# A change to a kernel

A Trainium2 kernel in raw Bass. Each change is traced through the code before it is run; then its result is given, and at the end why.

## The inputs

From the reference program:

~~~python
D_MODEL = 1024
BATCH = 1
SEQ = 512
DEPTH = 2
DEC_BATCH = 8
DEC_SEQ = 4
PAST_LEN = 1024
PAGE_SIZE = 128
N_ATTN_LAYERS = (DEPTH + 1) // 2
N_CONV_LAYERS = DEPTH // 2
A_WIDTH = D_MODEL // 2
HD_A = 64
H_A = A_WIDTH // (2 * HD_A)
DK_A = 2 * HD_A
DV_A = 2 * HD_A
B_WIDTH = D_MODEL - A_WIDTH
CONV_B_WIDTH = 31
C_WIDTH = D_MODEL
CONV_C_WIDTH = 3
IN_EVEN = 3 * A_WIDTH + 2 * B_WIDTH
N_GROUPS = 4
EXPERTS_PER_GROUP = 8
N_EXPERTS = N_GROUPS * EXPERTS_PER_GROUP
TOP_K_IN_GROUP = 2
F_EXPERT = 512
MOE_BLOCK = 128
Q_BLOCK = 128
ALIBI_MAX = 8.0
EPS = 1e-6
NEG_BIG = -1e30
kernel_name = 'hybrid_diffattn_conformer_shortconv_hmoe_step'
~~~

The reference program's inputs, by name, type and shape:

~~~text
x_prompt: float32 [1, 512, 1024]
x_sample: float32 [8, 4, 1024]
cache_k: float32 [1, 80, 128, 4, 128]
cache_v: float32 [1, 80, 128, 4, 128]
state_conv_b: float32 [1, 8, 30, 512]
state_conv_c: float32 [1, 8, 2, 1024]
page_table: int32 [8, 8]
c_prompt: float32 [1, 1024]
c_sample: float32 [8, 1024]
norm_mix_g: float32 [2, 1024]
norm_ffn_g: float32 [2, 1024]
w_ada: float32 [2, 1024, 6144]
b_ada: float32 [2, 6144]
w_in_a: float32 [1, 1024, 2560]
q_norm_g: float32 [1, 2, 64]
k_norm_g: float32 [1, 2, 64]
lam_q1: float32 [1, 64]
lam_k1: float32 [1, 64]
lam_q2: float32 [1, 64]
lam_k2: float32 [1, 64]
subln_g: float32 [1, 128]
convb_w: float32 [1, 31, 1, 512]
convb_b: float32 [1, 512]
convb_ln_g: float32 [1, 512]
convb_ln_b: float32 [1, 512]
w_out_a: float32 [1, 1024, 1024]
w_in_c: float32 [1, 1024, 3072]
convc_w: float32 [1, 3, 1, 1024]
w_out_c: float32 [1, 1024, 1024]
w_group: float32 [2, 1024, 4]
b_group: float32 [2, 4]
w_router: float32 [2, 1024, 32]
b_router: float32 [2, 32]
w_gate_up: float32 [2, 32, 1024, 1024]
w_down: float32 [2, 32, 512, 1024]
~~~

## The kernel

This version passes the check below. Parts that the changes do not touch are left out, as marked.

~~~python
from contextlib import ExitStack
import numpy as np
import concourse.bass as bass
from concourse import mybir
F32 = mybir.dt.float32
I32 = mybir.dt.int32
ALU = mybir.AluOpType
ACT = mybir.ActivationFunctionType
AX = mybir.AxisListType.X
P = 128
D = 1024
KD = D // P
TP, NSEQ, TS = 512, 8, 4
NS = NSEQ * TS
T = TP + NS
NT = TP // P + 1
LS = NT - 1
H, HD = 4, 64
PAST, PAGE = 1024, 128
NPG = PAST // PAGE
BW = 31
# ... lines 22 to 34 stand in the diff
NR = E + G
MODS = 6
SLOT = 4096
NSLOT = 6
NRING = 9
C_ID, C_ONE, C_UP, C_I32, C_I32M, C_GRPM, C_I32N, C_ROW, C_FAR, C_PASS, C_EPS, C_SUM, NC = (
# ... lines 41 to 43 left out
def constants():
    c = np.zeros((P, NC), np.float32)
    p = np.arange(P)
    turn = np.arange(E)
# ... lines 48 to 50 left out
    c[:, C_I32:C_I32 + E] = np.arange(E)
    c[:, C_I32M:C_I32M + E] = np.arange(E) - 99
    c[:, C_GRPM:C_GRPM + E] = np.arange(E) // EG - 99
# ... lines 54 to 60 stand in the diff
    return c
def slot_numbers():
    return np.tile(np.arange(NB * CAP, dtype=np.float32), (P, 1))
# ... lines 64 to 68 left out
def sample_bias():
# ... lines 70 to 75 left out
    for g in range(2):
        dist = t[:, None] - (key % TS)[None, :]
        new.append(np.where((key[None, :] // TS == 4 * g + b[:, None]) & (dist >= 0), slope[:, None] * dist, -BIG))
    to = np.arange(64)
    own = (to // 16 == b[:, None]) & (to // 4 % 4 == h[:, None]) & (to % 4 == t[:, None])
# ... lines 81 to 107 stand in the diff
            return ctx.enter_context(nc.sbuf_tensor(name, shape, dt))
        def sem(name):
            return ctx.enter_context(nc.semaphore(name))
        ring = sb("ring", [P, NSLOT, SLOT])
        X = sb("X", [P, NT, D])
        M_ = sb("M", [P, M_W + W_N])
# ... lines 114 to 116 left out
        C = sb("C", [P, NC])
        modT = sb("modT", [P, 2 * MODS * KD, 9])
        scT = sb("scT", [P, 4, KD, 9])
# ... lines 120 to 131 left out
        ps = ctx.enter_context(nc.psum_tensor("ps", [P, 8, 512], F32))
        x_dram = nc.dram_tensor("x_rows", (XR, D), F32).ap()
        ident, ones, upper = C[:, C_ID:C_ID + P], C[:, C_ONE:C_ONE + P], C[:, C_UP:C_UP + P]
# ... lines 135 to 141 left out
        def w(at, *dims, rows=P, of=W, base=0):
            v = of[0:rows, base + at:base + at + int(np.prod(dims))]
            if len(dims) == 1:
                return v
            n = "abcd"[:len(dims)]
            return v.rearrange(f"p ({' '.join(n)}) -> p {' '.join(n)}", **dict(zip(n, dims)))
# ... lines 148 to 157 left out
        KT = hflat[:, H * T:2 * H * T].rearrange("p (h t) -> p h t", h=H)
        sq = hflat[:, 2 * H * T:2 * H * T + 512]
        zT = hflat[:, 0:KD * T].rearrange("p (c t) -> p c t", c=KD)
# ... lines 161 to 168 stand in the diff
            return ring[:, s, :] if s < NSLOT else M_[:, M_SLOT[s - NSLOT]:M_SLOT[s - NSLOT] + SLOT]
        tflat = hT[:, :, :].rearrange("p c t -> p (c t)")
        in_turn = (LS,) + tuple(range(LS))
# ... lines 172 to 179 left out
        def store_rows(eng, at, y, done_sem, parts=2):
            r, n = P // parts, D // parts
            for z in range(parts):
                eng.dma_start(x_dram[at, n * z:n * z + n], y[r * z:r * z + r, :]).then_inc(done_sem, 16)
# ... lines 184 to 191 left out
        def mod(l, m):
            return modT[:, MODS * KD * l + KD * m:MODS * KD * l + KD * m + KD, :]
        slot_in = [sem(f"slot_in{s}") for s in range(NRING)]
        v_in = [sem(f"v_in{j}") for j in range(2)]
        phase_end = sem("phase_end")
        S = {n: sem(n) for n in (
# ... lines 198 to 202 left out
            "on_sq on_mm on_root on_ok ln_mm ln_x ln_sq ln_root ln_n out_dma "
            "bch_mm cg_ok z_ok vs_in vs_tr vs_ok vo_tr vo_ok dve carried rows_set pad_set c_in misc_in route_in").split()}
# ... lines 205 to 221 stand in the diff
            return steps.index((c, k)) + 1
        order_v = (0, 1, 2, 3, 4, 6, 7, 5)
# ... lines 224 to 232 left out
        base_in = [in0, in1]
        def linker(eng, name):
            n = [0]
            def link(ins):
                n[0] += 1
                ins.then_inc(S[name], 1)
                eng.wait_ge(S[name], n[0])
            return link
        def meet(eng, k):
            eng.drain().then_inc(phase_end, 1)
# ... lines 243 to 250 stand in the diff
                with eng.Fori(0, ways[0]) as i:
                    at = first + i * int(np.prod(ways[1:]))
                    with eng.If(passes > at):
# ... lines 254 to 257 left out
                    eng.nop()
            with eng.If(passes > 1):
                before = eng.value_load(tab[l][0:1, 1, bass.ds(e, 1)], min_val=0, max_val=XTRA - 1)
# ... lines 261 to 275 stand in the diff
        @block.sync
        def _(sp):
            def load(s, src):
                sp.dma_start(ring[:, s, :].rearrange("p (k n) -> p k n", k=KD), src).then_inc(slot_in[s], 16)
# ... lines 280 to 286 left out
            for s, col in enumerate((3, 4, 0, 1, 2)):
                if s >= 2:
                    sp.wait_ge(S["ada_mm"], s - 1)
                load(s, wina[:, :, 512 * col:512 * col + 512])
            sp.wait_ge(S["ada_mm"], ADA0)
# ... lines 292 to 306 left out
            sp.wait_ge(S["u_mm"], 4)
            cache(0, 0, ck)
            cache(1, 1, ck)
            for n in range(ADA0 + 1, ADA):
                if n < ADA0 + 4:
                    sp.wait_ge(S["tok_mm"], NT * (n - ADA0))
                else:
                    sp.wait_ge(S["ada_mm"], n - 3)
                ada_load(n)
            sp.wait_ge(S["ada_mm"], ADA - 3)
            load(5, wouta[:, :, 0:512])
            sp.wait_ge(S["ada_mm"], ADA)
            load(4, wouta[:, :, 512:1024])
            for n in range(2, NSEQ):
                sp.wait_ge(S["sp_kt"], 8 * (n - 1))
                cache(n % 2, n, ck)
            for n in (6, 7):
# ... lines 324 to 330 stand in the diff
                    sp.dma_start(slot(3 * j + k).rearrange("p (k n) -> p k n", k=4), src).then_inc(
                        slot_in[3 * j + k], 16)
                for s in range(NSLOT):
                    if l == 0 and s < 4:
                        sp.wait_ge(S["sp_ov"], (6, 7, 5, 8)[s])
                    elif l == 0:
                        layer_wait(sp, 0, "wo_mm", NT if s == 5 else 2 * NT)
                    elif s < 2:
                        layer_wait(sp, 1, "wo_mm", NT * (s + 1))
                    else:
                        sp.wait_ge(S["bch_mm"], 4 * (s // 3 + 1))
# ... lines 342 to 351 stand in the diff
                        sp.wait_ge(M[name], done(l, n))
                        part(e, i % 3, k)
                with sp.Fori(0, 2) as q:
# ... lines 355 to 358 left out
            def slots_done(l, n):
                for k, name in enumerate(("g0_mm", "gu_mm", "down_mm")):
                    sp.wait_ge(M[name], done(l, n))
# ... lines 362 to 364 left out
            for j in range(2):
                if j:
                    for i in range(NT):
                        sp.wait_ge(y_in[i], 32)
# ... lines 369 to 377 left out
        def _(pe):
            mm, tr = nc.tensor.matmul, nc.tensor.transpose
# ... lines 380 to 383 left out
            pe.sem_inc(F["products"], 4)
# ... lines 385 to 430 left out
            def norm_transposes(l):
# ... lines 432 to 439 left out
                for c in range(KD):
                    x = tr(ps[:, 4, NS * c:NS * c + NS], Hb[0:NS, LS, P * c:P * c + P], ident[0:NS, 0:NS])
# ... lines 442 to 459 stand in the diff
                    for i in range(NT):
                        u = n * NT + i
                        if i == LS - 1:
# ... lines 463 to 474 left out
            pe.wait_ge(slot_in[0], 16)
            pe.wait_ge(slot_in[1], 16)
# ... lines 477 to 702 left out
            mm(ps[:, 4, 0:H * NS], ones, sq[:, 0:H * NS], start=True, stop=True).then_inc(S["on_mm"], 1)
# ... lines 704 to 710 stand in the diff
            def ffn(l, k0):
                layer_wait(pe, l, "wo_mul", 2 * NT)
                def logits(i):
                    layer_wait(pe, l, "ev2a", min(2 * i + 2, 2 * LS + 1))
# ... lines 715 to 721 left out
                for i in range(LS):
                    layer_wait(pe, l, "h_ok", i + 1)
# ... lines 724 to 731 left out
                layer_wait(pe, l, "h_ok", NT)
# ... lines 733 to 735 left out
                logits(LS - 1)
                logits(LS)
                layer_wait(pe, l, "r_ok", 1)
# ... lines 739 to 843 stand in the diff
            h_spreads(1)
# ... lines 845 to 865 left out
            for c in range(KD):
                if c >= 2:
                    pe.wait_ge(S["z_ok"], c - 1)
                for s in range(3):
                    r = 3 * (c // 4) + s
                    if c % 4 == 0:
                        pe.wait_ge(slot_in[r], in0[r] + in_layer[r] + 16)
# ... lines 873 to 886 left out
            for c in range(KD):
                tr(ps[0:2, c // 4, P * (c % 4):P * (c % 4) + P], vK[:, c, :], ident)
# ... lines 889 to 895 stand in the diff
        @block.scalar
        def _(act):
            fn = nc.scalar.activation
            def copy(out, src, **k):
                return fn(out, src, ACT.Copy, **k)
            def ld(dst, src, name="params_in"):
# ... lines 902 to 909 stand in the diff
            ld(C[:, :], a["consts"], "c_in")
            act.dma_start(X[:, 0:4, :], a["x_prompt"][0].rearrange("(i p) d -> p i d", p=P)).then_inc(S["x_in"], 16)
            act.dma_start(X[0:NS, LS, :], a["x_sample"].rearrange("s t d -> (s t) d")).then_inc(S["x_in"], 16)
# ... lines 913 to 922 left out
            fn(W[0:9, W_C:W_C + D], W[0:9, W_C:W_C + D], ACT.Silu).then_inc(S["c_ev"], 1)
            act.wait_ge(S["c_tr"], 1)
            copy(cT[:, :, 0:9], bank(7, KD, 9)).then_inc(S["c_ev"], 1)
# ... lines 926 to 969 left out
            def gates(l, name, to=w(W_G, D), to_s=w(W_GS, D, rows=NS), b=4):
                layer_wait(act, l, name + "_mm", 1)
                for z in range(2):
                    copy(to[:, 512 * z:512 * z + 512], ps[:, b + z, :]).then_inc(L[name + "_ev"], 1)
                    copy(to_s[:, 512 * z:512 * z + 512], ps[0:NS, b + 2 + z, :]).then_inc(L[name + "_ev"], 1)
# ... lines 975 to 1125 left out
            fn(sq[:, 0:H * NS].rearrange("p (h t) -> p h t", h=H), hT[:, 0:H, TP:T], ACT.Square).then_inc(S["on_sq"], 1)
            act.wait_ge(S["on_mm"], H + 1)
            root(w(W_RN, H * NS), ps[:, 4, 0:H * NS], 2 * HD).then_inc(S["on_root"], 1)
            h_rows(0)
# ... lines 1130 to 1137 stand in the diff
                    r = rows(i)
                    layer_wait(act, l, "wo_add", NT + i + 1)
                    fn(w(W_SC, D, rows=r), X[0:r, i, :], ACT.Square, accum_out=st[0:r, i:i + 1]).then_inc(L["rms2_sum"], 1)
                    layer_wait(act, l, "rms2_sum", i + 1)
                    root(st[0:r, 8 + i:9 + i], st[0:r, i:i + 1], D).then_inc(L["rms2_root"], 1)
                for i in range(LS):
                    for z in range(2):
                        layer_wait(act, l, "tr2", 2 * i + z + 1)
                        copy(hT[:, 4 * z:4 * z + 4, toks(i)], bank(2 * (i % 2) + z, 4, P)).then_inc(L["ev2a"], 1)
                layer_wait(act, l, "tr2", 2 * LS + 1)
                copy(hT[:, :, TP:T], bank(4, KD, NS)).then_inc(L["ev2a"], 1)
# ... lines 1149 to 1198 stand in the diff
                ya = y_pair(i, 0)
                fn(ya, ya, ACT.Copy, scale=wts[0:rows(i), 0, i:i + 1]).then_inc(L["y_w1"], 1)
            def norm_tile(j):
                i, r = in_turn[j], rows(in_turn[j])
                layer_wait(act, 0, "y_add", j + 1)
                fn(Hb[0:r, i, :], X[0:r, i, :], ACT.Square, accum_out=st[0:r, i:i + 1]).then_inc(L["rms1_sum"], 1)
# ... lines 1205 to 1212 stand in the diff
                if j + 1 < NT:
                    combine(0, j + 1)
                norm_tile(j)
            act.dma_start(w(W_ST, D, rows=16), a["state_conv_c"][0].rearrange("s t c -> (s t) c")).then_inc(S["vs_in"], 16)
            for c in range(0, KD, 2):
                layer_wait(act, 1, "tr1", c + 2)
                fn(hT[:, c, 0:TP], ps[:, c, :], ACT.Identity, scale=scT[:, 1, c, 0:1],
                   bias=mod(1, 0)[:, c, 0:1]).then_inc(L["ev1a"], 1)
# ... lines 1221 to 1251 left out
        def _(dve):
# ... lines 1253 to 1255 left out
            def b3(x, n):
                return x.unsqueeze(len(x.shape)).to_broadcast(list(x.shape) + [n])
# ... lines 1258 to 1306 left out
            def conv_step(n):
# ... lines 1308 to 1310 left out
                to = V[:, c if c < 3 else LS, :] if k % 2 else cv[:, c, 0:TP]
# ... lines 1312 to 1451 left out
            def gather(i):
                n = order_v[i]
                dve.wait_ge(S["sp_ot"], i + 1)
                v.tensor_copy(hT[:, 0:H, TP + TS * n:TP + TS * n + TS], bank(3, H, TS)).then_inc(
# ... lines 1456 to 1467 left out
            shares(1)
# ... lines 1469 to 1479 stand in the diff
                link(v.reciprocal(st[0:r, 16 + i:17 + i], st[0:r, 8 + i:9 + i]))
                hv = Hb[0:r, i, :]
                x = stt(out=hv, in0=X[0:r, i, :], scalar=st[0:r, 16 + i:17 + i], in1=w(W_AP if i < LS else W_AS, D, rows=r),
                        op0=ALU.mult, op1=ALU.mult)
                link(x)
                tt(hv, hv, w(W_BP if i < LS else W_BS, D, rows=r), ALU.add).then_inc(L["h_ok"], 1)
# ... lines 1486 to 1488 left out
            link(v.reciprocal(rn, rn))
# ... lines 1490 to 1496 stand in the diff
                for u in range(2 * NT):
# ... lines 1498 to 1501 left out
                    tt(w(W_YB, 2, 512, rows=rows(i))[:, u % 2, :], ps[0:rows(i), u % 4, :],
                       w((W_G if i < LS else W_GS) + 512 * z, 512, rows=rows(i)), ALU.mult).then_inc(L["wo_mul"], 1)
                    if l == 0 and u > NT:
                        h_tile(l, u - NT - 1)
            out_mul(0)
# ... lines 1507 to 1513 stand in the diff
                cum = w(R_CUM, NT + 1, E)
                ex, pa, pb = (w(R_EX + 48 * n, 48) for n in range(3))
                bef, far = (w(R_EX + 144 + 32 * n, E) for n in range(2))
# ... lines 1517 to 1552 left out
                v.tensor_copy(st[:, 86:87], st[:, 80:81]).then_inc(L["r_dif"], 1)
# ... lines 1554 to 1570 left out
                v.tensor_copy(idx[:, :, :].rearrange("p k i -> p (k i)"), st[:, 24:24 + 2 * NT]).then_inc(L["idx_ok"], 1)
                link(ts(tab[l][:, 0, :], ex[0:1, 16:48], 1.0, None, ALU.add))
                link(tt(late[:, 0:1], late[:, 0:1], pa[:, 47:48], ALU.add))
                v.tensor_copy(tab[l][:, 1, :], bef[0:1, :]).then_inc(L["bounds"], 1)
                layer_wait(dve, l, "r_exp", 1)
# ... lines 1576 to 1579 left out
                link(tt(w2, w1, st[:, 76:81], ALU.mult))
# ... lines 1581 to 1592 stand in the diff
                        v.tensor_copy(flat(xT2), ps[:, 0, 0:KD * XC]).then_inc(F["dve"], 1)
                        dve.wait_ge(F["act"], c)
# ... lines 1595 to 1622 stand in the diff
                layer_wait(dve, 1, "rms1_root", j + 1)
# ... lines 1624 to 1628 left out
            for j in range(NT):
# ... lines 1630 to 1632 left out
                if j == 1:
# ... lines 1634 to 1636 left out
                    tt(hs, hs, b3(mod(1, 0)[:, :, 1:9], TS), ALU.add).then_inc(L["ev1d"], 1)
# ... lines 1638 to 1647 left out
            for c in range(KD):
# ... lines 1649 to 1658 left out
                for k in (1, 2):
                    link(stt(out=y3[:, 0:TP], in0=vp[:, k:k + TP], scalar=ccw[:, k, c:c + 1], in1=y3[:, 0:TP],
                             op0=ALU.mult, op1=ALU.add))
                    link(stt(out=y3s, in0=vS[:, c, :, k:k + TS], scalar=ccw[:, k, c:c + 1], in1=y3s,
                             op0=ALU.mult, op1=ALU.add))
# ... lines 1664 to 1670 stand in the diff
                combine(1, j)
        @block.gpsimd
        def _(pool):
            g = nc.gpsimd
            meet(pool, 0)
            for u in range(2 * NT):
# ... lines 1677 to 1680 left out
                g.tensor_tensor(rv, rv, qkg[0:r, u // NT:u // NT + 1, :].to_broadcast([r, H, P]), ALU.mult).then_inc(
# ... lines 1682 to 1721 left out
            def ffn(l, k0):
                layer_wait(pool, l, "h_ok", NT)
                layer_wait(pool, l, "idx_ok", 1)
                for i in range(NT):
                    for k in range(2):
                        g.indirect_dma_start(out=x_dram, out_offset=bass.IndirectOffsetOnAxis(
                            ap=idx[0:rows(i), k, i:i + 1], axis=0), in_=Hb[0:rows(i), i, :], in_offset=None,
                            bounds_check=XR - 1, oob_is_err=False).then_inc(L["disp"], 16)
# ... lines 1730 to 1744 stand in the diff
                carry(pool)
                for i in in_turn:
                    for k in range(2):
                        g.indirect_dma_start(out=y_pair(i, k), out_offset=None, in_=x_dram,
                                             in_offset=bass.IndirectOffsetOnAxis(ap=idx[0:rows(i), k, i:i + 1], axis=0),
                                             bounds_check=XR - 1, oob_is_err=False).then_inc(y_in[i], 16)
# ... lines 1751 to 1768 left out
    given.update(consts=constants(), prompt_bias=prompt_bias(), sample_bias=sample_bias(), slot_numbers=slot_numbers())
# ... lines 1770 to 1777 left out
~~~

## The check

Each version is built for the chip and then run in the instruction-level simulator with its race detector on. The run must end, and the outputs must be finite and agree with the reference within bounds. A version can fail by a data race, a semaphore race, a deadlock, NaN or inf, wrong values, a read of memory that it has not written, or a refusal by the build. The simulator fills memory that was never written with NaN and refuses most reads of bytes that still belong to an earlier tile.

## Change 1, to the kernel above

~~~diff
--- before.py
+++ after.py
@@ -22,13 +22,14 @@
 PAD = BW - 1
 E, G, EG = 32, 4, 8
 FE = 512
-CAP = 64
+CAP = 32
 XC = 32
 NB = 1 + 16
 assert CAP + XC * (NB - 1) >= T
-PAIRS = E // 2
+GROUPS = -(-E // 3)
+NEAR = (E + 1) * CAP
 XTRA = 2 * (2 * T // XC)
-XR = -(-(E * CAP + (XTRA + NB - 1) * XC) // P) * P
+XR = -(-(NEAR + (XTRA + NB - 1) * XC) // P) * P
 BIG = 1e30
 EPS = 1e-6
 LAM_INIT = 0.2
@@ -54,7 +55,7 @@
     tok = p[:, None] + P * np.arange(NT)
     c[:, C_I32N:C_I32N + NT * E] = np.where(tok[:, :, None] < T, expert_of(turn) - 99, -1).reshape(P, -1)
     c[:, C_ROW:C_ROW + E] = CAP * turn
-    c[:, C_FAR:C_FAR + E] = E * CAP - CAP - CAP * turn
+    c[:, C_FAR:C_FAR + E] = NEAR - CAP - CAP * turn
     c[:, C_PASS:C_PASS + NB - 1] = CAP + XC * np.arange(NB - 1)
     c[:, C_EPS] = EPS
     c[:, C_SUM:C_SUM + 32] = (p[:, None] % 32) == np.arange(32)
@@ -81,27 +82,28 @@
     return np.concatenate([past] + new + [own & (m[:, None] == k) for k in range(2)], 1).astype(np.float32)
 W_PRM, W_C, W_LAM = 0, 512, 1536
 W_U, W_US, W_CV, W_V, W_RAW, W_SG = 0, 2168, 3256, 5432, 7992, 9528
-W_N = W_SG + T
+W_N = 10240
+assert W_SG + T <= W_N
 W_PT, W_E = W_RAW, W_CV
 W_QB, W_S, W_KT, W_PS, W_OS, W_CM = 1216, 2240, 3296, 7992, 8568, 9592
 W_RN = W_US
 W_VP, W_CG, W_Y3, W_VS, W_VK, W_VN, W_ST = 0, 514, 1602, 2146, 2530, 2546, 3072
 W_AP, W_BP, W_AS, W_BS = 4096, 5120, 6144, 7168
 R_LG, R_ME, R_HOT, R_CC, R_CUM, R_T, R_M2, R_PR, R_MH, R_TH, R_EX = (
-    2048, 2232, 2392, 2712, 2872, 3064, 3224, 3384, 3544, 3864, 4376)
+    4096, 4280, 4440, 4760, 4920, 5112, 5272, 5432, 5592, 5912, 6424)
 assert R_TH + E * (NB - 1) <= R_EX
 M_HB, M_HT, M_W = 0, NT * D, NT * D + KD * T
-M_XG, M_XT, M_Y = M_HB, M_HB + 1024, M_HB + 4096
-M_HH, M_HHT, M_XT2, M_HH2, M_HHT2, M_Y2, M_END = M_HT, M_HT + 512, M_HT + 1024, M_HT + 1280, M_HT + 1408, M_HT + 1536, M_HT + 1792
-M_SLOT = (M_END + SLOT, M_END + 2 * SLOT, M_END)
-W_G2, T_G2S = 8704, 3072
+M_XG, M_XT, M_Y, M_HH, M_HHT, M_XT2, M_HH2, M_HHT2, M_Y2 = (
+    M_HB + np.array([0, 1024, 1792, 2560, 2944, 3328, 3584, 3712, 3840])).tolist()
+M_SLOT = (M_HT, M_HT + SLOT, M_HT + 2 * SLOT)
+W_G2, W_G2S = 9216, 8192
+M_RB, M_RA = M_HT + 3328, M_HT + 3584
 W_ROW = 2048
 W_AR = W_US + 512
 W_G, W_YB, W_SC, W_GS = 0, 1024, 2048, 8192
-W_RA, W_RB = 9760, 8448
-assert W_RA + KD * NS <= W_N and W_RB + KD * NS <= W_G2 and R_EX + 6 * 48 <= W_BP
-assert M_W + W_G2 + D <= M_SLOT[1] + SLOT <= M_W + W_RA and M_SLOT[1] <= M_W + W_G2 and M_W + R_EX + 6 * 48 <= M_SLOT[1]
-assert M_SLOT[2] <= M_HT + T_G2S and M_HT + T_G2S + D <= M_W
+W_RA, W_RB, W_RG = 9760, 8448, 7936
+assert W_RA + KD * NS <= W_N and W_G2 + D <= W_N and W_G2S + D <= W_G2 and W_RG + KD * NS <= W_G2S and M_Y2 + 256 <= M_HB + LS * D
+assert M_SLOT[2] + SLOT <= M_W + W_RG and M_SLOT[2] <= M_W + R_LG and M_SLOT[1] >= M_HT + KD * T - D
 def hybrid_step(nc, a, o):
     with ExitStack() as ctx:
         def sb(name, shape, dt=F32):
@@ -161,8 +163,10 @@
         vS, vK, vN = w(W_VS, KD, NSEQ, 2 + TS), w(W_VK, KD, 2), w(W_VN, KD, NS)
         def m(at, *dims):
             return w(at - M_W, *dims, of=M_, base=M_W)
-        xg, xT = m(M_XG, D), m(M_XT, 3, KD, P)
-        hh, hhT, yh = m(M_HH, 2, 256), m(M_HHT, 2, 2, P), m(M_Y, 2, 512)
+        xg, xT = m(M_XG, D)[0:3 * CAP], m(M_XT, KD, 3 * CAP)
+        hh, hhT, yh = m(M_HH, 3, P), m(M_HHT, 3, 4, CAP), m(M_Y, 3, 256)
+        rep_a, rep_b = ((w(W_RA, KD, NS), m(M_RA, KD, NS)), (w(W_RB, KD, NS), m(M_RB, KD, NS)))
+        rep_gate, rep_gate2 = w(W_RA, KD, NS), w(W_RG, KD, NS)
         xg2, xT2 = X[XC:2 * XC, LS, :], m(M_XT2, KD, XC)
         hh2, hhT2, yh2 = m(M_HH2, P), m(M_HHT2, 4, XC), m(M_Y2, 256)
         def slot(s):
@@ -205,17 +209,17 @@
         per_layer = dict(rms1_sum=NT, rms1_root=1, rms1_inv=1, rms2_sum=NT, rms2_root=NT, xn_a=2, xn_d=3, tr1=KD + 1,
                          ev1a=4, ev1d=5, gate_mm=1, gate_ev=4, wo_mm=2 * NT, wo_mul=2 * NT, wo_add=2 * NT, bc_mm=1,
                          bc_ev=8, rep_ok=4, h_ok=NT, disp=32 * NT, tr2=2 * LS + 1, ev2a=2 * LS + 1, lg_mm=1,
-                         r_dif=1, r_exp=1, r_ok=1, cnt_mm=1, idx_ok=1, bounds=1, gate2_mm=2,
+                         r_dif=1, r_exp=1, r_ok=1, cnt_mm=1, idx_ok=1, bounds=1, gate2_mm=1,
                          gate2_ev=4, y_w1=NT, y_add=NT)
         L = {n: sem(n) for n in per_layer}
         def layer_wait(eng, l, name, n):
             eng.wait_ge(L[name], per_layer[name] * l + n)
         M = {n: sem("m_" + n) for n in "xt_mm xa_ok xd_ok g0_mm gu_mm silu_ok h_ok ht_mm ht_ok down_mm y_ok".split()}
         x_in = sem("x_rows_in")
-        y_out = [sem(f"y_rows_out{j}") for j in range(2)]
+        y_out = [sem(f"y_rows_out{j}") for j in range(3)]
         y_in = [sem(f"y_pair_in{i}") for i in range(NT)]
         F = {n: sem("f_" + n) for n in "gathered products act dve stored".split()}
-        AHEAD = 2
+        AHEAD = 3
         steps = [(c, k) for c in range(4) for k in range(BW + 1)]
         WITH_U, WITH_QK = 18, 8
         def conv_done(c, k):
@@ -243,8 +247,10 @@
             eng.wait_ge(phase_end, 4 * (k + 1))
         def done(l, n):
             return n + (E * l + AHEAD + 1)
-        def pdone(l, p):
-            return p + (PAIRS * l + AHEAD + 1)
+        def gdone(l, q):
+            return q + (GROUPS * l + AHEAD + 1)
+        def stored(l, j):
+            return 64 * len(range(j, E, 3)) * l + 64
         def further(eng, l, e, one_pass, ways=(4, 4)):
             passes = eng.value_load(tab[l][0:1, 0, bass.ds(e, 1)], min_val=1, max_val=NB)
             def some(ways, first, before):
@@ -261,15 +267,12 @@
                 some(ways, 1, before)
                 eng.nop()
             eng.nop()
-        def each_expert(eng, step, between=lambda: None):
-            with eng.Fori(0, E // 6) as q:
-                for i in range(0, 6, 2):
-                    p = 3 * q + i // 2
-                    step(6 * q + i, 0, p, i // 2, (i % 3, 2 * q + i // 3), first=True)
-                    step(6 * q + i + 1, 1, p, i // 2, ((i + 1) % 3, 2 * q + (i + 1) // 3), nxt=((i // 2 + 1) % 3, p + 1))
-            between()
-            step(E - 2, 0, PAIRS - 1, 0, (0, E // 3))
-            step(E - 1, 1, PAIRS - 1, 0, (1, E // 3))
+        def each_expert(eng, step):
+            with eng.Fori(0, E // 3) as q:
+                for j in range(3):
+                    step(3 * q + j, j, q, more=True)
+            for j in range(E % 3):
+                step(E - E % 3 + j, j, E // 3)
         def carry(eng):
             eng.sem_inc(S["carried"], 1)
         block = ctx.enter_context(nc.Block())
@@ -324,7 +327,7 @@
                 sp.wait_ge(S["sp_kt"], 8 * (n + 1))
                 cache(n % 2, n, cvd)
             def experts(l):
-                gu = a["w_gate_up"][l].rearrange("e (k p) n -> e p k n", p=P)
+                gu = a["w_gate_up"][l].rearrange("e (p k) n -> e p k n", p=P)
                 dn = a["w_down"][l].rearrange("e (k p) n -> e p k n", p=P)
                 def part(e, j, k):
                     src = gu[e, :, 4 * k:4 * k + 4, :] if k < 2 else dn[e, :, :, :]
@@ -342,10 +345,10 @@
                     part(EG * (s // 3), s // 3, s % 3)
                 layer_wait(sp, l, "h_ok", NT)
                 layer_wait(sp, l, "lg_mm", 1)
+                part(2 * EG, 2, 0)
                 part(2 * EG, 2, 1)
+                layer_wait(sp, l, "bounds", 1)
                 part(2 * EG, 2, 2)
-                layer_wait(sp, l, "bounds", 1)
-                part(2 * EG, 2, 0)
                 def step(q, i):
                     n, e = 12 * q + i, EG * ((i + 3) % G) + 3 * q + (i + 3) // G
                     for k, name in enumerate(("g0_mm", "gu_mm", "down_mm")):
@@ -442,18 +445,18 @@
                 x.then_inc(L["tr1"], 1)
                 layer_wait(pe, l, "ev1a", 4)
                 layer_wait(pe, l, "ev1d", 5)
-            def spread(l, n, src, b0, at=W_RA):
+            def spread(l, n, src, b0, rep):
                 for c in range(KD):
                     mm(ps[:, b0 + c // 4, P * (c % 4):P * (c % 4) + P], src[:, c, 0:1].to_broadcast([P, P]), ident,
                        start=True, stop=True)
                 layer_wait(pe, l, "rep_ok", n)
                 for c in range(KD):
-                    x = mm(ps[0:NS, b0 + 2 + c // 4, P * (c % 4):P * (c % 4) + P], w(at, KD, NS)[:, c, :], ident,
+                    x = mm(ps[0:NS, b0 + 2 + c // 4, P * (c % 4):P * (c % 4) + P], rep[:, c, :], ident,
                            start=True, stop=True)
                 return x
             def h_spreads(l):
-                spread(l, 1, scT[:, 2 + l, :, :], 0)
-                spread(l, 2, mod(l, 3), 4, W_RB).then_inc(L["bc_mm"], 1)
+                spread(l, 1, scT[:, 2 + l, :, :], 0, rep_a[l])
+                spread(l, 2, mod(l, 3), 4, rep_b[l]).then_inc(L["bc_mm"], 1)
             def out_proj(l, yT, slots, arrived):
                 for n, s in enumerate(slots):
                     pe.wait_ge(slot_in[s], arrived[n])
@@ -704,7 +707,7 @@
             pe.wait_ge(S["on_root"], H + 1)
             h_spreads(0)
             layer_wait(pe, 0, "bc_ev", 4)
-            spread(0, 3, mod(0, 2), 0).then_inc(L["gate_mm"], 1)
+            spread(0, 3, mod(0, 2), 0, rep_gate).then_inc(L["gate_mm"], 1)
             meet(pe, 5)
             layer_wait(pe, 0, "gate_ev", 4)
             out_proj(0, hT, (5, 4), (in0[5], in0[4]))
@@ -739,105 +742,82 @@
                 mm(ps[:, 6, 0:E * NT + E], ones, w(R_CUM, E * NT + E), start=True, stop=False, skip_group_check=True)
                 mm(ps[:, 6, 0:E * NT], upper, w(R_CC, E * NT), start=False, stop=True, skip_group_check=True).then_inc(
                     L["cnt_mm"], 1)
+                spread(l, 4, mod(l, 5), 0, rep_gate2).then_inc(L["gate2_mm"], 1)
                 meet(pe, k0)
-                def gate_up(xt, j, group, half, signal):
+                def gate_up(xt, j, half):
                     for k in range(4 * half, 4 * half + 4):
-                        at = slot(3 * group + half)[:, D * (k % 4):D * (k % 4) + D].rearrange("p (g f) -> p g f", g=2)
-                        for z in range(2):
-                            x = mm(ps[CAP * z:CAP * z + CAP, 2 + j, :], xt[:, k, :], at[:, :, 256 * z:256 * z + 256],
+                        at = slot(3 * j + half)[:, D * (k % 4):D * (k % 4) + D].rearrange("p (g f) -> p g f", g=2)
+                        for z in range(4):
+                            x = mm(ps[CAP * z:CAP * z + CAP, 2 + j, 0:256], xt[:, k, :], at[:, :, P * z:P * z + P],
                                    start=(k == 0), stop=(k == KD - 1))
-                    x.then_inc(signal, 1)
-                def h_turns(src, j, signal):
-                    for k in range(2):
-                        x = tr(ps[:, 4 + 3 * j, P * k:P * k + P], src[:, P * k:P * k + P], ident)
-                    x.then_inc(signal, 1)
-                def down(ht, j, group, signal):
+                    return x
+                def h_turn(src, j):
+                    return tr(ps[:, 2 + j, 256:256 + P], src, ident)
+                def down(ht, j):
                     for k in range(FE // P):
-                        for z in range(2):
-                            at = D * k + 512 * z
-                            x = mm(ps[CAP * z:CAP * z + CAP, 5 + j, :], ht[:, k % 2, CAP * (k // 2):CAP * (k // 2) + CAP],
-                                   slot(3 * group + 2)[:, at:at + 512], start=(k == 0), stop=(k == FE // P - 1))
-                    x.then_inc(signal, 1)
-                def pair_turns(lane, p):
-                    pe.wait_ge(x_in, p * 16 + (16 * PAIRS * l + 16))
-                    pe.wait_ge(M["xa_ok"], pdone(l, p - 1))
-                    pe.wait_ge(M["xd_ok"], pdone(l, p - 1))
+                        for z in range(4):
+                            at = D * k + 256 * z
+                            x = mm(ps[CAP * z:CAP * z + CAP, 5 + j, 0:256], ht[:, k, :], slot(3 * j + 2)[:, at:at + 256],
+                                   start=(k == 0), stop=(k == FE // P - 1))
+                    return x
+                def group_turns(q):
+                    pe.wait_ge(x_in, q * 16 + (16 * GROUPS * l + 16))
+                    pe.wait_ge(M["xa_ok"], gdone(l, q - 1))
+                    pe.wait_ge(M["xd_ok"], gdone(l, q - 1))
                     carry(pe)
+                    n = 3 * CAP
                     for k in range(KD):
-                        x = tr(ps[:, k // 4, P * (k % 4):P * (k % 4) + P], xg[:, P * k:P * k + P], ident)
+                        x = tr(ps[:, k // 4, n * (k % 4):n * (k % 4) + n], xg[:, k:D:KD], ident[0:n, 0:n])
                     x.then_inc(M["xt_mm"], 1)
-                def step(n, j, p, lane, home, first=False, nxt=None):
-                    group, turn = home
+                def step(n, j, q, more=False):
                     def landed(k):
-                        pe.wait_ge(slot_in[3 * group + k], turn * 16 + (base_in[l][3 * group + k] + 16))
+                        pe.wait_ge(slot_in[3 * j + k], q * 16 + (base_in[l][3 * j + k] + 16))
                     def one_pass(c):
                         pe.wait_ge(F["gathered"], c * 16)
-                        pe.wait_ge(M["xa_ok"], pdone(l, p))
+                        pe.wait_ge(M["xa_ok"], gdone(l, q))
                         carry(pe)
                         for k in range(KD):
-                            x = tr(ps[:, 0, XC * k:XC * k + XC], xg2[:, P * k:P * k + P], ident[XC:2 * XC, XC:2 * XC])
+                            x = tr(ps[:, 0, XC * k:XC * k + XC], xg2[:, k:D:KD], ident[XC:2 * XC, XC:2 * XC])
                         x.then_inc(F["products"], 1)
                         pe.wait_ge(F["dve"], c * 4 - 3)
-                        pe.wait_ge(M["h_ok"], done(l, n - 2))
+                        pe.wait_ge(M["h_ok"], done(l, n - 3))
                         for half in range(2):
                             landed(half)
                             carry(pe)
-                            for k in range(4 * half, 4 * half + 4):
-                                at = slot(3 * group + half)[:, D * (k % 4):D * (k % 4) + D].rearrange("p (g f) -> p g f", g=2)
-                                for z in range(4):
-                                    x = mm(ps[XC * z:XC * z + XC, 2 + j, 0:256], xT2[:, k, :], at[:, :, P * z:P * z + P],
-                                           start=(k == 0), stop=(k == KD - 1))
+                            x = gate_up(xT2, j, half)
                         x.then_inc(F["products"], 1)
                         pe.wait_ge(F["dve"], c * 4 - 2)
-                        pe.wait_ge(M["ht_ok"], done(l, n - 2))
-                        tr(ps[:, 4 + 3 * j, 0:P], hh2, ident).then_inc(F["products"], 1)
+                        pe.wait_ge(M["ht_ok"], done(l, n - 3))
+                        h_turn(hh2, j).then_inc(F["products"], 1)
                         pe.wait_ge(F["dve"], c * 4 - 1)
-                        pe.wait_ge(M["y_ok"], done(l, n - 2))
+                        pe.wait_ge(M["y_ok"], done(l, n - 3))
                         landed(2)
-                        for k in range(4):
-                            for z in range(4):
-                                at = D * k + 256 * z
-                                x = mm(ps[XC * z:XC * z + XC, 5 + j, 0:256], hhT2[:, k, :],
-                                       slot(3 * group + 2)[:, at:at + 256], start=(k == 0), stop=(k == 3))
-                        x.then_inc(F["products"], 1)
+                        down(hhT2, j).then_inc(F["products"], 1)
                     further(pe, l, n, one_pass, ways=(2, 2, 2, 2))
-                    pe.wait_ge(M["xa_ok"], pdone(l, p))
-                    pe.wait_ge(M["xd_ok"], pdone(l, p))
-                    pe.wait_ge(M["h_ok"], done(l, n - 2))
-                    xt = xT[:, lane, :, CAP * j:CAP * j + CAP]
+                    if j == 0:
+                        pe.wait_ge(M["xa_ok"], gdone(l, q))
+                        pe.wait_ge(M["xd_ok"], gdone(l, q))
+                    pe.wait_ge(M["h_ok"], done(l, n - 3))
+                    xt = xT[:, :, CAP * j:CAP * j + CAP]
                     landed(0)
                     carry(pe)
-                    gate_up(xt, j, group, 0, M["g0_mm"])
+                    gate_up(xt, j, 0).then_inc(M["g0_mm"], 1)
                     landed(1)
                     carry(pe)
-                    gate_up(xt, j, group, 1, M["gu_mm"])
-                    if nxt is not None:
-                        pair_turns(*nxt)
+                    gate_up(xt, j, 1).then_inc(M["gu_mm"], 1)
+                    if more and j == 2:
+                        group_turns(q + 1)
                     pe.wait_ge(M["h_ok"], done(l, n))
-                    pe.wait_ge(M["ht_ok"], done(l, n - 2))
+                    pe.wait_ge(M["ht_ok"], done(l, n - 3))
                     carry(pe)
-                    h_turns(hh[:, j, :], j, M["ht_mm"])
+                    h_turn(hh[:, j, :], j).then_inc(M["ht_mm"], 1)
                     landed(2)
                     pe.wait_ge(M["ht_ok"], done(l, n))
-                    pe.wait_ge(M["y_ok"], done(l, n - 2))
+                    pe.wait_ge(M["y_ok"], done(l, n - 3))
                     carry(pe)
-                    down(hhT[:, j], j, group, M["down_mm"])
-                def second_gate():
-                    pe.wait_ge(M["xa_ok"], pdone(l, PAIRS - 1))
-                    pe.wait_ge(M["xd_ok"], pdone(l, PAIRS - 1))
-                    for c in range(KD):
-                        x = mm(ps[:, c // 4, P * (c % 4):P * (c % 4) + P], mod(l, 5)[:, c, 0:1].to_broadcast([P, P]), ident,
-                               start=True, stop=True)
-                    x.then_inc(L["gate2_mm"], 1)
-                    layer_wait(pe, l, "rep_ok", 4)
-                    layer_wait(pe, l, "gate2_ev", 2)
-                    for c in range(KD):
-                        x = mm(ps[0:NS, c // 4, P * (c % 4):P * (c % 4) + P], w(W_RA, KD, NS)[:, c, :], ident,
-                               start=True, stop=True)
-                    x.then_inc(L["gate2_mm"], 1)
-                    layer_wait(pe, l, "gate2_ev", 4)
-                pair_turns(0, 0)
-                each_expert(pe, step, second_gate)
+                    down(hhT[:, j], j).then_inc(M["down_mm"], 1)
+                group_turns(0)
+                each_expert(pe, step)
             ffn(0, 6)
             for n in ("h_ok", "ht_ok", "y_ok"):
                 pe.wait_ge(M[n], done(0, E - 1))
@@ -889,7 +869,7 @@
             for c in range(KD):
                 x = tr(ps[0:NS, 2 + c // 4, P * (c % 4):P * (c % 4) + P], vN[:, c, :], ident)
             x.then_inc(S["vo_tr"], 1)
-            spread(1, 3, mod(1, 2), 4).then_inc(L["gate_mm"], 1)
+            spread(1, 3, mod(1, 2), 4, rep_gate).then_inc(L["gate_mm"], 1)
             pe.wait_ge(S["vo_ok"], 4)
             out_proj(1, zT, (0, 1), (in1[0], in1[1]))
             ffn(1, 8)
@@ -902,8 +882,8 @@
                 act.dma_start(dst, src).then_inc(S[name], 16)
             for n in ("xa_ok", "silu_ok", "y_ok"):
                 act.sem_inc(M[n], AHEAD)
-            for j in range(2):
-                act.sem_inc(y_out[j], 32)
+            for j in range(3):
+                act.sem_inc(y_out[j], 64)
             act.sem_inc(F["stored"], 64)
             ld(W[0:1, W_C:W_C + D], a["c_prompt"], "c_in")
             ld(W[1:9, W_C:W_C + D], a["c_sample"], "c_in")
@@ -1130,8 +1110,8 @@
             gates(0, "gate", b=0)
             meet(act, 5)
             def ffn(l, k0):
-                def rows_in(p):
-                    act.dma_start(xg, x_dram[bass.ds(P * p, P), :]).then_inc(x_in, 16)
+                def rows_in(q):
+                    act.dma_start(xg, x_dram[bass.ds(3 * CAP * q, 3 * CAP), :]).then_inc(x_in, 16)
                 for n in range(2):
                     sample_row(SMP_WO[l] + n, 4 + n, smp_rows_wo[n])
                 for i in range(NT):
@@ -1149,50 +1129,44 @@
                 layer_wait(act, l, "r_dif", 1)
                 fn(st[:, 56:76], st[:, 56:76], ACT.Exp)
                 fn(st[:, 76:81], st[:, 76:81], ACT.Exp).then_inc(L["r_exp"], 1)
+                gates(l, "gate2", w(W_G2, D), w(W_G2S, D, rows=NS), 0)
                 layer_wait(act, l, "disp", 32 * NT)
                 rows_in(0)
                 meet(act, k0)
                 def flat(x):
                     return x.rearrange("p a b -> p (a b)")
-                def pair_turned(lane, p):
-                    act.wait_ge(M["xt_mm"], pdone(l, p))
-                    act.wait_ge(M["gu_mm"], done(l, 2 * p - 3))
+                def group_turned(q):
+                    act.wait_ge(M["xt_mm"], gdone(l, q))
+                    act.wait_ge(M["gu_mm"], done(l, 3 * q - 1))
                     carry(act)
-                    copy(flat(xT[:, lane, 0:4, :]), ps[:, 0, :]).then_inc(M["xa_ok"], 1)
-                def step(n, j, p, lane, home, first=False, nxt=None):
+                    copy(flat(xT[:, 0:4, :]), ps[:, 0, 0:12 * CAP]).then_inc(M["xa_ok"], 1)
+                def step(n, j, q, more=False):
                     def one_pass(c):
                         act.wait_ge(F["products"], c * 4 + 2)
                         carry(act)
                         fn(hh2, ps[:, 2 + j, 0:P], ACT.Silu).then_inc(F["act"], 1)
                         act.wait_ge(F["dve"], c * 4)
                         carry(act)
-                        store_rows(act, bass.ds(c * XC + (E * CAP - XC), XC), yh2, F["stored"], 4)
-                    if first:
+                        store_rows(act, bass.ds(c * XC + (NEAR - XC), XC), yh2, F["stored"], 4)
+                    if more and j == 0:
                         carry(act)
-                        rows_in(p + 1)
+                        rows_in(q + 1)
                     further(act, l, n, one_pass)
                     act.wait_ge(M["gu_mm"], done(l, n))
-                    act.wait_ge(M["ht_mm"], done(l, n - 2))
+                    act.wait_ge(M["ht_mm"], done(l, n - 3))
                     carry(act)
-                    fn(hh[:, j, :], ps[:, 2 + j, 0:256], ACT.Silu).then_inc(M["silu_ok"], 1)
-                    if nxt is not None:
-                        pair_turned(*nxt)
+                    fn(hh[:, j, :], ps[:, 2 + j, 0:P], ACT.Silu).then_inc(M["silu_ok"], 1)
+                    if more and j == 2:
+                        group_turned(q + 1)
                     act.wait_ge(M["down_mm"], done(l, n))
-                    act.wait_ge(y_out[j], p * 32 + (32 * PAIRS * l + 32))
+                    act.wait_ge(y_out[j], q * 64 + stored(l, j))
                     carry(act)
-                    copy(yh[:, j, :], ps[:, 5 + j, :]).then_inc(M["y_ok"], 1)
+                    copy(yh[:, j, :], ps[:, 5 + j, 0:256]).then_inc(M["y_ok"], 1)
                     act.wait_ge(M["y_ok"], done(l, n))
                     carry(act)
-                    store_rows(act, bass.ds(CAP * n, CAP), yh[:, j, :], y_out[j])
-                def second_gate():
-                    for z in range(2):
-                        layer_wait(act, l, "gate2_mm", 1)
-                        copy(w(W_G2 + 512 * z, 512), ps[:, z, :]).then_inc(L["gate2_ev"], 1)
-                    for z in range(2):
-                        layer_wait(act, l, "gate2_mm", 2)
-                        copy(tflat[0:NS, T_G2S + 512 * z:T_G2S + 512 * z + 512], ps[0:NS, z, :]).then_inc(L["gate2_ev"], 1)
-                pair_turned(0, 0)
-                each_expert(act, step, second_gate)
+                    store_rows(act, bass.ds(CAP * n, CAP), yh[:, j, :], y_out[j], 4)
+                group_turned(0)
+                each_expert(act, step)
             def combine(l, j):
                 i = in_turn[j]
                 act.wait_ge(y_in[i], 32 * (l + 1))
@@ -1205,8 +1179,8 @@
                 layer_wait(act, 1, "rms1_sum", j + 1)
                 root(st[0:r, 8 + i:9 + i], st[0:r, i:i + 1], D).then_inc(L["rms1_root"], 1)
             ffn(0, 6)
-            for j in range(2):
-                act.wait_ge(y_out[j], 32 * PAIRS + 32)
+            for j in range(3):
+                act.wait_ge(y_out[j], stored(1, j))
             h_rows(1)
             combine(0, 0)
             for j in range(NT):
@@ -1469,11 +1443,11 @@
             for i in range(3, NSEQ):
                 gather(i)
             meet(dve, 4)
-            def repeat(src, at=W_RA):
-                v.tensor_copy(w(at, KD, NSEQ, TS), b3(src[:, :, 1:9], TS)).then_inc(L["rep_ok"], 1)
+            def repeat(src, to):
+                v.tensor_copy(to.rearrange("p c (s t) -> p c s t", t=TS), b3(src[:, :, 1:9], TS)).then_inc(L["rep_ok"], 1)
             def h_repeats(l):
-                repeat(scT[:, 2 + l, :, :])
-                repeat(mod(l, 3), W_RB)
+                repeat(scT[:, 2 + l, :, :], rep_a[l])
+                repeat(mod(l, 3), rep_b[l])
             def h_tile(l, i):
                 r = rows(i)
                 layer_wait(dve, l, "rms2_root", i + 1)
@@ -1490,7 +1464,7 @@
             stt(out=hT[:, 0:H, TP:T], in0=hT[:, 0:H, TP:T], scalar=subg, in1=rn, op0=ALU.mult, op1=ALU.mult).then_inc(
                 S["on_ok"], 1)
             layer_wait(dve, 0, "bc_mm", 1)
-            repeat(mod(0, 2))
+            repeat(mod(0, 2), rep_gate)
             meet(dve, 5)
             def out_mul(l):
                 layer_wait(dve, l, "gate_ev", 4)
@@ -1507,7 +1481,7 @@
             def ffn(l, k0):
                 for i in range(LS if l == 0 else 0, NT):
                     h_tile(l, i)
-                repeat(mod(l, 5))
+                repeat(mod(l, 5), rep_gate2)
                 lg = w(R_LG, NT, NR)
                 me, cc, t1, m2, pr = (w(x, NT, E) for x in (R_ME, R_CC, R_T, R_M2, R_PR))
                 hot, mh = w(R_HOT, 2, NT, E), w(R_MH, 2, NT, E)
@@ -1581,12 +1555,12 @@
                 meet(dve, k0)
                 def flat(x):
                     return x.rearrange("p a b -> p (a b)")
-                def pair_turned(lane, p):
-                    dve.wait_ge(M["xt_mm"], pdone(l, p))
-                    dve.wait_ge(M["gu_mm"], done(l, 2 * p - 3))
+                def group_turned(q):
+                    dve.wait_ge(M["xt_mm"], gdone(l, q))
+                    dve.wait_ge(M["gu_mm"], done(l, 3 * q - 1))
                     carry(dve)
-                    v.tensor_copy(flat(xT[:, lane, 4:8, :]), ps[:, 1, :]).then_inc(M["xd_ok"], 1)
-                def step(n, j, p, lane, home, first=False, nxt=None):
+                    v.tensor_copy(flat(xT[:, 4:8, :]), ps[:, 1, 0:12 * CAP]).then_inc(M["xd_ok"], 1)
+                def step(n, j, q, more=False):
                     def one_pass(c):
                         dve.wait_ge(F["products"], c * 4 + 1)
                         carry(dve)
@@ -1595,28 +1569,28 @@
                         carry(dve)
                         tt(hh2, hh2, ps[:, 2 + j, P:2 * P], ALU.mult).then_inc(F["dve"], 1)
                         dve.wait_ge(F["products"], c * 4 + 3)
-                        v.tensor_copy(flat(hhT2), ps[:, 4 + 3 * j, 0:P]).then_inc(F["dve"], 1)
+                        v.tensor_copy(flat(hhT2), ps[:, 2 + j, 256:256 + P]).then_inc(F["dve"], 1)
                         dve.wait_ge(F["products"], c * 4 + 4)
                         dve.wait_ge(F["stored"], c * 64)
                         carry(dve)
                         v.tensor_copy(yh2, ps[:, 5 + j, 0:256]).then_inc(F["dve"], 1)
                     further(dve, l, n, one_pass)
                     dve.wait_ge(M["silu_ok"], done(l, n))
-                    tt(hh[:, j, :], hh[:, j, :], ps[:, 2 + j, 256:512], ALU.mult).then_inc(M["h_ok"], 1)
-                    if nxt is not None:
-                        pair_turned(*nxt)
+                    tt(hh[:, j, :], hh[:, j, :], ps[:, 2 + j, P:2 * P], ALU.mult).then_inc(M["h_ok"], 1)
+                    if more and j == 2:
+                        group_turned(q + 1)
                     dve.wait_ge(M["ht_mm"], done(l, n))
-                    dve.wait_ge(M["down_mm"], done(l, n - 2))
+                    dve.wait_ge(M["down_mm"], done(l, n - 3))
                     carry(dve)
-                    v.tensor_copy(flat(hhT[:, j]), ps[:, 4 + 3 * j, 0:256]).then_inc(M["ht_ok"], 1)
-                pair_turned(0, 0)
+                    v.tensor_copy(flat(hhT[:, j]), ps[:, 2 + j, 256:256 + P]).then_inc(M["ht_ok"], 1)
+                group_turned(0)
                 each_expert(dve, step)
             def combine(l, j):
                 i, r = in_turn[j], rows(in_turn[j])
                 ya, yb, xv = y_pair(i, 0), y_pair(i, 1), X[0:rows(in_turn[j]), in_turn[j], :]
                 layer_wait(dve, l, "y_w1", j + 1)
                 link(stt(out=ya, in0=yb, scalar=wts[0:r, 1, i:i + 1], in1=ya, op0=ALU.mult, op1=ALU.add))
-                link(tt(ya, ya, w(W_G2, D) if i < LS else tflat[0:NS, T_G2S:T_G2S + D], ALU.mult))
+                link(tt(ya, ya, w(W_G2, D) if i < LS else w(W_G2S, D, rows=NS), ALU.mult))
                 tt(xv, xv, ya, ALU.add).then_inc(L["y_add"], 1)
             def norm_tile(j):
                 i, r = in_turn[j], rows(in_turn[j])
@@ -1664,7 +1638,7 @@
                 link(tt(zT[:, c, 0:TP], y3[:, 0:TP], ps[:, b, :], ALU.mult))
                 tt(zT[:, c, TP:T], y3[:, TP:T], smp_done[c // 4][:, c % 4, 0, :], ALU.mult).then_inc(S["z_ok"], 1)
             meet(dve, 7)
-            repeat(mod(1, 2))
+            repeat(mod(1, 2), rep_gate)
             out_mul(1)
             ffn(1, 8)
             for j in range(NT):
@@ -1730,15 +1704,15 @@
                 layer_wait(pool, l, "disp", 32 * NT)
                 layer_wait(pool, l, "bounds", 1)
                 meet(pool, k0)
-                def step(n, j, p, lane, home, first=False, nxt=None):
+                def step(n, j, q, more=False):
                     def one_pass(c):
                         pool.wait_ge(F["products"], c * 4 - 3)
                         carry(pool)
-                        pool.dma_start(xg2, x_dram[bass.ds(c * XC + (E * CAP - XC), XC), :]).then_inc(F["gathered"], 16)
+                        pool.dma_start(xg2, x_dram[bass.ds(c * XC + (NEAR - XC), XC), :]).then_inc(F["gathered"], 16)
                     further(pool, l, n, one_pass)
                 each_expert(pool, step)
-                for j in range(2):
-                    pool.wait_ge(y_out[j], 32 * PAIRS * (l + 1) + 32)
+                for j in range(3):
+                    pool.wait_ge(y_out[j], stored(l + 1, j))
                 before = pool.value_load(tab[l][0:1, 1, E - 1:E], min_val=0, max_val=XTRA - 1)
                 passes = pool.value_load(tab[l][0:1, 0, E - 1:E], min_val=1, max_val=NB)
                 pool.wait_ge(F["stored"], (before + passes) * 64)
~~~

### Trace

Step 1. Hunks in order.
- Constants: CAP 64→32, GROUPS = 11, NEAR = 33*32 = 1056, XR from NEAR; C_FAR follows.
- Layout: W_N = 10240; the R_* router scratch moves to W 4096 and up; the expert tiles pack into M_HB; slots 6..8 sit at M_HT, +4096, +8192; W_G2 moves to 9216; W_G2S, M_RA/M_RB and W_RG are new.
- Views: xg of 96 rows, xT [8,96], three-way hh, hhT, yh; rep_* views.
- Semaphores: gate2_mm = 1 per layer, three y_out, AHEAD 3, gdone, stored.
- each_expert: ten loop trips of three, then two.
- SP: gate/up rows as "(p k)"; slots 6 and 7 after lg_mm, slot 8 after bounds.
- PE, ACT, DVE, Pool: group of three experts, h turned into bank 2+j, gate2 spread before the meet.

Step 2. Do the asserts and layout hold? M_HT = 5120, M_W = 5120+4352 = 9472. Slots: 5120..9216, 9216..13312, 13312..17408. M_W+W_RG = 17408, equal to the slot end. M_SLOT[2] = 13312 <= 13568. The M_HB tiles: xg 0..1024, xT 768 to 1792, yh to 2560, hh to 2944, hhT to 3328, XT2 3584, HH2 3712, HHT2 3840, Y2 4096 = LS*D. W_G2S+D = 9216 = W_G2, and W_G2+D = 10240 = W_N. CAP+32*16 = 544 = T. All asserts hold. M_ grows by 168 floats, 672 bytes a partition; the whole sum cannot be formed because lines 120-131 are left out.

Step 3. Do rows address correctly? Expert n owns rows 32n..32n+31; group q loads 96 rows at 96q, and q = 10 ends at 1056 = NEAR. Overflow position 32 maps to 32*turn + 32 + 1056 - 32 - 32*turn = 1056; pass c = 1 reads `c * XC + (NEAR - XC)` = 1056. These agree. Rows 1024..1055 belong to no expert, yet group 10 transposes them. If never written, they would hold the simulator's NaN fill. The fill behind rows_set/pad_set is left out; the passing code also loads expert rows that no token filled, and XR (3840) is still a multiple of 128. No printed line shows a fill bounded by E*CAP.

Step 4. Does the math survive "(p k)"? Weight partition p, chunk k is row 8p+k. `xg[:, k:D:KD]` takes columns k+8p, and xg2 likewise. Transpose: [96,128] with ident[0:96,0:96] into 96 columns at 96*(k%4), at most 384 in a bank. Copies take 12*CAP = 384. Gate/up: quadrant z gets f block z, gate in columns 0:128, up in 128:256. h_turn yields [f, 32z+token], viewed as hhT[4,32]; down uses block k against dn "(k p)". yh quadrant z holds output columns 256z, which matches store_rows with four parts. Consistent.

Step 5. PSUM: can h_turn in bank 2+j collide with readers or corrupt the accumulation? It waits h_ok(n), after both ACT and DVE have read gate/up. The next gate_up in that bank is expert n+3; PE has already passed `pe.wait_ge(M["ht_ok"], done(l, n))` in step n before down, so DVE's read of 256:384 is over. The gate sums are complete before h_turn, so cleared bits hurt nothing. In a further pass, PE waits F dve c*4-1 before moving on. The four z outputs are in separate quadrants, which the Trainium skill's PSUM page treats as independent zero regions. Closed.

Step 6. Counters. Preset 3: after expert n a count is n+4 = done(0,n); done(-3) = 1 is met at once. Groups: group_turns(0) plus q+1 for q = 0..9 make 11 = GROUPS, also 11 x_in loads. A middle trip, q = 5: rows_in(6) at j = 0 follows xt_mm gdone(5), so xg is free; xT is overwritten only after gu_mm done(17), and PE reads it for n = 18 after xa_ok and xd_ok gdone(6). The tail n = 30, 31 uses j = 0, 1, q = 10, with no further turn. stored(1,j): 11, 11, 10 stores of 64 plus 64; step n = 31 waits 10*64+64, preset plus ten stores. slot_in uses group j and turn q, equal to n%3 and n//3. The presets of xt_mm and others are in left-out lines and AHEAD is their only visible name.

Step 7. Slot loads over live scratch. Slots 6 and 7 cover hT and W 0..3840. lg_mm follows all logits from hT, and W_G, W_YB, W_SC are finished before h_ok NT. Slot 8 covers R 4096..6632, and bounds is raised by the last printed copy from `bef`. The gate2 operand at 7936 and W_G2S at 8192 lie beyond. R now overlaps W_AP..W_AS; if its writes follow lg_mm, they follow h_ok of every tile. The first R write is left out.

Step 8. gate2 before the meet: a cycle? DVE's fourth rep_ok precedes routing; PE spreads after cnt_mm; ACT's Exp raises r_exp before gates, so DVE is not held. ACT reads banks 0..3 before its meet, and group_turns(0) writes bank 0 after it. DVE combine reads W_G2 after the meet as well, so dropping PE's gate2_ev waits leaves no gap.

Step 9. New overlap: `repeat(mod(l, 5), rep_gate2)` writes W 7936..8192, inside W_BS 7168..8192, directly after h_tile(LS) reads W_BS. Is this a race? Both are DVE instructions, reader first; no semaphore lies between. The Vector page says the next op does not start until the pipe empties; its hazard warning concerns a read after a write. The write therefore trails the reads, though a detector demanding a semaphore would object. This stays a residual risk.

Step 10. Layer 1 repeats at M_RB/M_RA (hT 3328..3840), inside slot 6. The last slot 6 read is gate_up of n = 29; DVE has waited on ht_mm of n = 31, and PE matmuls finish in order. Later, layer 1 writes hT (hT[:,6,512:544] is 3776..3808, within rep_a[1]) only after tr1, which PE raises after h_spreads(1) if the left-out lines keep that order. Leaving W_RA and W_RB free here is needed, because W_G2 and W_G2S stay live through combine(0). rep_gate in layer 1 is written after `meet(dve, 7)`, when combine(0) is over.

Step 11. Weighing. No certain fault appears. The riskiest new access is the W_RG write over W_BS, closed by DVE's in-order start; next is h_turn in bank 2+j, closed by PE's wait on ht_ok done(l, n). The left-out fill of rows 1024..1055 and the SBUF total remain unseen. The forecast is a pass, with a data race as the likeliest alternative.

Verdict before the run: it passes the check (chance of passing: 77 in 100).

### Result

The version failed with a data race.

~~~text
RaceCondition: Single-core race (core 0)
WRITE(M) without proper synchronization with prior op READ(M) which is DVE instruction #520, but this WRITE is only synchronized with DVE instructions through #519.
Prior Instruction I-10006 : DVE TensorTensor wait:S[dve]>=137 out=[dt.float32@M_set+4096:[[19712, 32], [1, 1024]]] in=[dt.float32@M_set+4096:[[19712, 32], [1, 1024]], dt.float32@M_set+16640:[[19712, 32], [1, 1024]]] op=AluOpType.add  update:S[h_ok]++1
Current Instruction I-10007 : DVE TensorCopy out=[dt.float32@M_set+17408:[[19712, 128], [1, 256]]] in=[dt.float32@modT_set+361:[[864, 128], [9, 8], [1, 8], [0, 4]]]  update:S[rep_ok]++1
~~~

## Trying a fix

Step 9 found this pair: I-10006 (DVE #520) reads W_BS at M 16640..17664 and I-10007 writes `rep_gate2` at 17408..17664, ordered only through #519. A repair can make DVE wait for its own last `h_ok`; that also orders the moved R scratch behind W_AP..W_AS.

~~~diff
--- before.py
+++ after.py
@@ -1482,4 +1482,5 @@
                 for i in range(LS if l == 0 else 0, NT):
                     h_tile(l, i)
+                layer_wait(dve, l, "h_ok", NT)
                 repeat(mod(l, 5), rep_gate2)
                 lg = w(R_LG, NT, NR)
~~~

All NT increments of `h_ok` in a layer come from earlier DVE instructions, so the wait cannot deadlock, and its last increment belongs to I-10006 itself. The count is NT in layer 0 and 2 * NT in layer 1; no space is added. The first race stopped the run early, so the new expert loop, the unprinted fill of rows 1024..1055 and the layer 1 reuse of hT could still hide a second fault. A pass is likelier. Chance of passing: 77 in 100.

The patched version passed the check.

The pass confirms that the missing wait was the fault. It cures it: `h_ok` is raised by the add that reads `W_BS`, and `rep_gate2` is written only after that wait. It waits for nothing past the add, since the last increment is that add's own, and gives up the freedom of the copy, and of what DVE issues after it, to start before the add completes. No second fault showed; the patched version was not run on a chip. The wait on `h_ok` is one repair, not the only one that the pair allows: any wait that shows the add complete would order it, and a place for `rep_gate2` outside the bytes that the add reads would remove it.

## Why change 1 failed

The deciding rule comes from the checker's message: program order on DVE does not order a write behind an earlier DVE read of the same bytes; before the write DVE has to have executed an explicit drain after the reader, or have waited on an increment that shows the reader complete, either the reader's own or one ordered after it. Before the change, this `repeat` wrote `W_RA` = 9760, outside `W_BS`, so the address protected it.

Harm on a chip is unclear: the Trainium skill's VectorE page describes a drain after each op, then says that an op that is not held starts earlier.

The trace in hindsight. Step 9 went wrong. It noted "no semaphore lies between", then closed the pair on "the next op does not start until the pipe empties". The same page adds that a next op that is not held starts earlier. The printed operands start at partition 0, so nothing there establishes that the copy is held.

The step also set the checker's demand for a semaphore aside as residual risk, although the forecast is about that checker. The kernel's own `link` helper, which makes DVE wait on its own increments between dependent steps, showed that the kernel does not rely on program order there, although most of its printed uses are for reads after writes. Step 11 then repeated "closed by DVE's in-order start".

The doubt of step 3 about rows 1024..1055 did not come true: the patched version keeps those rows and passed.

To carry over. When a change moves a buffer that DVE writes onto bytes that an earlier DVE instruction reads, look between the two for an explicit drain, or for a semaphore wait that shows the reader complete, by its own increment or by one ordered after it; program order on DVE does not satisfy this checker.
